# Sample-token query broadcast for the cached-key scores: diagonal multiply and ones-matmul replaced by a transpose, a small DRAM bounce and a broadcast DMA

A Trainium2 kernel in raw Bass, reviewed for correctness before it was run.

## The reference

~~~python
import math, functools
import jax, jax.numpy as jnp
from jax import lax
import numpy as np
D_MODEL = 1024
BATCH = 1
SEQ = 1024
DEPTH = 2
DEC_BATCH = 8
DEC_SEQ = 1
PAST_LEN = 1024
PAGE_SIZE = 128
MIX_W = D_MODEL
POOL_W = MIX_W // 2
POOL_WINDOWS = (2, 4, 8, 16)
POOL_GROUPS = len(POOL_WINDOWS)
POOL_GC = POOL_W // POOL_GROUPS
POOL_HIST = max(POOL_WINDOWS) - 1
ATTN_W = MIX_W - POOL_W
HEAD_DIM = 64
VDIM = 2 * HEAD_DIM
N_HEADS = ATTN_W // VDIM
IN_W = POOL_W + 3 * ATTN_W
D_FF = 2816
CONV_W = 3
ROPE_THETA = 10000.0
Q_BLOCK = 128
EPS = 1e-6
kernel_name = "hymba_pool_diffattn_convffn_step"
F32 = jnp.float32
def rms_norm(x, g):
    xf = x.astype(F32)
    y = xf * lax.rsqrt(jnp.mean(xf * xf, axis=-1, keepdims=True) + EPS)
    return (y * g.astype(F32)).astype(x.dtype)
def lambda_init(layer):
    return 0.8 - 0.6 * math.exp(-0.3 * layer)
def rope(x, pos):
    half = HEAD_DIM // 2
    inv = 1.0 / (ROPE_THETA ** (jnp.arange(half, dtype=F32) * (2.0 / HEAD_DIM)))
    ang = pos.astype(F32)[:, None] * inv[None, :]
    cos = jnp.cos(ang)[None, :, None, None, :]
    sin = jnp.sin(ang)[None, :, None, None, :]
    xf = x.astype(F32)
    x1, x2 = xf[..., :half], xf[..., half:]
    return jnp.concatenate([x1 * cos - x2 * sin, x2 * cos + x1 * sin], axis=-1).astype(x.dtype)
def pool_mixer(u, prev, pos, pool_w, pool_scale):
    B, T, _ = u.shape
    ext = jnp.concatenate([prev, u], axis=1)
    c = jnp.cumsum(ext.astype(F32), axis=1)
    c = jnp.concatenate([jnp.zeros((B, 1, POOL_W), F32), c], axis=1)
    cg = c.reshape(B, POOL_HIST + T + 1, POOL_GROUPS, POOL_GC)
    end = cg[:, POOL_HIST + 1:]
    means = []
    for g, w in enumerate(POOL_WINDOWS):
        start = cg[:, POOL_HIST + 1 - w: POOL_HIST + 1 - w + T, g]
        cnt = jnp.minimum(pos + 1, w).astype(F32)[None, :, None]
        means.append((end[:, :, g] - start) / cnt)
    mean = jnp.stack(means, axis=2)
    ug = u.astype(F32).reshape(B, T, POOL_GROUPS, POOL_GC)
    d = (mean - ug).astype(u.dtype)
    y = jnp.einsum('btgc,gcd->btgd', d, pool_w) * pool_scale.reshape(POOL_GROUPS, POOL_GC)
    return y.reshape(B, T, POOL_W), ext[:, -POOL_HIST:]
def diff_core(q, k, v, q_pos, k_pos, lam):
    s = jnp.einsum('bqhcd,bkhcd->bhcqk', q, k).astype(F32) * (HEAD_DIM ** -0.5)
    mask = k_pos[None, :] <= q_pos[:, None]
    s = jnp.where(mask, s, -jnp.inf)
    p = jax.nn.softmax(s, axis=-1)
    a = p[:, :, 0] - lam * p[:, :, 1]
    return jnp.einsum('bhqk,bkhe->bqhe', a.astype(v.dtype), v)
def prompt_attention(q, k, v, lam, *, pos):
    B, S = q.shape[0], q.shape[1]
    nb = S // Q_BLOCK
    qb = jnp.moveaxis(q.reshape(B, nb, Q_BLOCK, N_HEADS, 2, HEAD_DIM), 1, 0)
    pb = pos.reshape(nb, Q_BLOCK)
    ob = lax.map(lambda a: diff_core(a[0], k, v, a[1], pos, lam), (qb, pb))
    return jnp.moveaxis(ob, 0, 1).reshape(B, S, N_HEADS, VDIM)
def sample_attention(q, k, v, lam, *, pos, cache_k_l, cache_v_l, page_table):
    DB, T = q.shape[0], q.shape[1]
    past = page_table.shape[1] * cache_k_l.shape[1]
    k_past = cache_k_l[page_table].reshape(DB, past, N_HEADS, 2, HEAD_DIM)
    v_past = cache_v_l[page_table].reshape(DB, past, N_HEADS, VDIM)
    k_all = jnp.concatenate([k_past, k.astype(k_past.dtype)], axis=1)
    v_all = jnp.concatenate([v_past, v.astype(v_past.dtype)], axis=1)
    k_pos = jnp.arange(past + T, dtype=jnp.int32)
    return diff_core(q, k_all, v_all, pos, k_pos, lam)
def conv_ffn(h, prev, w_up, conv_w, conv_b, w_down):
    up = h @ w_up
    a, b = up[..., :D_FF], up[..., D_FF:]
    ext = jnp.concatenate([prev, a], axis=1)
    c = lax.conv_general_dilated(ext, conv_w[:, None, :].astype(ext.dtype), window_strides=(1,),
                                 padding='VALID', dimension_numbers=('NWC', 'WIO', 'NWC'),
                                 feature_group_count=D_FF) + conv_b
    return (jax.nn.silu(c) * b) @ w_down, ext[:, -(CONV_W - 1):]
def layer(x, pos, prev_pool, prev_conv, attend, lam_init, p):
    B, T, _ = x.shape
    h = rms_norm(x, p['norm1_g'])
    proj = h @ p['w_in']
    u = proj[..., :POOL_W]
    q = proj[..., POOL_W:POOL_W + ATTN_W].reshape(B, T, N_HEADS, 2, HEAD_DIM)
    k = proj[..., POOL_W + ATTN_W:POOL_W + 2 * ATTN_W].reshape(B, T, N_HEADS, 2, HEAD_DIM)
    v = proj[..., POOL_W + 2 * ATTN_W:].reshape(B, T, N_HEADS, VDIM)
    q, k = rope(q, pos), rope(k, pos)
    pool_y, new_pool = pool_mixer(u, prev_pool, pos, p['pool_w'], p['pool_scale'])
    lam = (jnp.exp(jnp.sum(p['lam_q1'].astype(F32) * p['lam_k1'].astype(F32)))
           - jnp.exp(jnp.sum(p['lam_q2'].astype(F32) * p['lam_k2'].astype(F32))) + lam_init)
    o = attend(q, k, v, lam)
    attn_y = (rms_norm(o, p['subln_g']) * (1.0 - lam_init)).reshape(B, T, ATTN_W)
    x = x + jnp.concatenate([pool_y, attn_y.astype(pool_y.dtype)], axis=-1) @ p['w_out']
    f, new_conv = conv_ffn(rms_norm(x, p['norm2_g']), prev_conv, p['w_up'], p['conv_w'],
                           p['conv_b'], p['w_down'])
    return x + f, k, v, new_pool, new_conv
def setup_inputs(seed: int = 0) -> dict:
    key = jax.random.key(seed)
    ks = jax.random.split(key, 24)
    n = lambda i, shape: jax.random.normal(ks[i], shape, F32)
    n_pages = PAST_LEN // PAGE_SIZE
    n_used = DEC_BATCH * n_pages
    n_pool = n_used + max(1, n_used // 4)
    page_table = jax.random.permutation(ks[0], n_pool)[:n_used].reshape(DEC_BATCH, n_pages).astype(jnp.int32)
    return {
        "x_prompt": n(1, (BATCH, SEQ, D_MODEL)),
        "x_sample": n(2, (DEC_BATCH, DEC_SEQ, D_MODEL)),
        "cache_k": n(3, (DEPTH, n_pool, PAGE_SIZE, N_HEADS, VDIM)),
        "cache_v": n(4, (DEPTH, n_pool, PAGE_SIZE, N_HEADS, VDIM)),
        "state_pool": n(5, (DEPTH, DEC_BATCH, POOL_HIST, POOL_W)),
        "state_conv": n(6, (DEPTH, DEC_BATCH, CONV_W - 1, D_FF)),
        "page_table": page_table,
        "norm1_g": 1.0 + 0.02 * n(7, (DEPTH, D_MODEL)),
        "w_in": n(8, (DEPTH, D_MODEL, IN_W)) * D_MODEL ** -0.5,
        "pool_w": n(9, (DEPTH, POOL_GROUPS, POOL_GC, POOL_GC)) * POOL_GC ** -0.5,
        "pool_scale": 1.0 + 0.1 * n(10, (DEPTH, POOL_W)),
        "lam_q1": 0.1 * n(11, (DEPTH, HEAD_DIM)),
        "lam_k1": 0.1 * n(12, (DEPTH, HEAD_DIM)),
        "lam_q2": 0.1 * n(13, (DEPTH, HEAD_DIM)),
        "lam_k2": 0.1 * n(14, (DEPTH, HEAD_DIM)),
        "subln_g": 1.0 + 0.02 * n(15, (DEPTH, VDIM)),
        "w_out": n(16, (DEPTH, MIX_W, D_MODEL)) * MIX_W ** -0.5,
        "norm2_g": 1.0 + 0.02 * n(17, (DEPTH, D_MODEL)),
        "w_up": n(18, (DEPTH, D_MODEL, 2 * D_FF)) * D_MODEL ** -0.5,
        "conv_w": n(19, (DEPTH, CONV_W, D_FF)) * CONV_W ** -0.5,
        "conv_b": 0.01 * n(20, (DEPTH, D_FF)),
        "w_down": n(21, (DEPTH, D_FF, D_MODEL)) * D_FF ** -0.5,
        "final_g": 1.0 + 0.02 * n(22, (D_MODEL,)),
    }
def reference(x_prompt, x_sample, cache_k, cache_v, state_pool, state_conv, page_table,
              norm1_g, w_in, pool_w, pool_scale, lam_q1, lam_k1, lam_q2, lam_k2, subln_g,
              w_out, norm2_g, w_up, conv_w, conv_b, w_down, final_g):
    B, S, _ = x_prompt.shape
    DB, T, _ = x_sample.shape
    past = page_table.shape[1] * cache_k.shape[2]
    pos_p = jnp.arange(S, dtype=jnp.int32)
    pos_s = past + jnp.arange(T, dtype=jnp.int32)
    xp, xs = x_prompt, x_sample
    kp_l, vp_l, poolp_l, convp_l = [], [], [], []
    ks_l, vs_l, pools_l, convs_l = [], [], [], []
    for l in range(DEPTH):
        p = dict(norm1_g=norm1_g[l], w_in=w_in[l], pool_w=pool_w[l], pool_scale=pool_scale[l],
                 lam_q1=lam_q1[l], lam_k1=lam_k1[l], lam_q2=lam_q2[l], lam_k2=lam_k2[l],
                 subln_g=subln_g[l], w_out=w_out[l], norm2_g=norm2_g[l], w_up=w_up[l],
                 conv_w=conv_w[l], conv_b=conv_b[l], w_down=w_down[l])
        li = lambda_init(l)
        xp, kp, vp, poolp, convp = layer(
            xp, pos_p, jnp.zeros((B, POOL_HIST, POOL_W), xp.dtype),
            jnp.zeros((B, CONV_W - 1, D_FF), xp.dtype),
            functools.partial(prompt_attention, pos=pos_p), li, p)
        xs, ksn, vsn, pools, convs = layer(
            xs, pos_s, state_pool[l], state_conv[l],
            functools.partial(sample_attention, pos=pos_s, cache_k_l=cache_k[l],
                              cache_v_l=cache_v[l], page_table=page_table), li, p)
        kp_l.append(kp.reshape(B, S // PAGE_SIZE, PAGE_SIZE, N_HEADS, VDIM))
        vp_l.append(vp.reshape(B, S // PAGE_SIZE, PAGE_SIZE, N_HEADS, VDIM))
        poolp_l.append(poolp)
        convp_l.append(convp)
        ks_l.append(ksn.reshape(DB, T, N_HEADS, VDIM))
        vs_l.append(vsn)
        pools_l.append(pools)
        convs_l.append(convs)
    y_prompt = rms_norm(xp, final_g)
    y_sample = rms_norm(xs, final_g)
    k_new_prompt = jnp.stack(kp_l)
    v_new_prompt = jnp.stack(vp_l)
    pool_new_prompt = jnp.stack(poolp_l)
    conv_new_prompt = jnp.stack(convp_l)
    k_new_sample = jnp.stack(ks_l)
    v_new_sample = jnp.stack(vs_l)
    pool_new_sample = jnp.stack(pools_l)
    conv_new_sample = jnp.stack(convs_l)
    return (y_prompt, y_sample, k_new_prompt, v_new_prompt, pool_new_prompt, conv_new_prompt,
            k_new_sample, v_new_sample, pool_new_sample, conv_new_sample)
_drawn_inputs = setup_inputs
def setup_inputs(seed=0):
    import zlib
    import numpy as np
    out = dict(_drawn_inputs(seed))
    spreads = {}
    factors = {'subln_g': 4.849, 'conv_b': 21.941, 'final_g': 8.065, 'norm2_g': 2.806}
    for name, (base, spread) in spreads.items():
        noise = np.random.default_rng([zlib.crc32(name.encode()), seed]).standard_normal(out[name].shape)
        drawn = base * np.exp(spread * noise) if base else spread * noise
        out[name] = __import__('jax').numpy.asarray(drawn.astype(out[name].dtype))
    for name, factor in factors.items():
        out[name] = (out[name] * factor).astype(out[name].dtype)
    return out
~~~

## The kernel before

This version passed the check below.

Parts that the change does not touch are left out, as marked.

~~~python
import math
from contextlib import ExitStack
import numpy as np
import concourse.bass as bass
from concourse import mybir
F32 = mybir.dt.float32
F32R = mybir.dt.float32r
I32 = mybir.dt.int32
BF16 = mybir.dt.bfloat16
ALU = mybir.AluOpType
ACT = mybir.ActivationFunctionType
AX_X = mybir.AxisListType.X
P = 128
D_MODEL, SEQ, DEPTH, DEC_BATCH = 1024, 1024, 2, 8
PAST_LEN, PAGE_SIZE = 1024, 128
N_PAGES = PAST_LEN // PAGE_SIZE
RUN = 8
GROUPS = PAGE_SIZE // RUN
assert GROUPS * N_PAGES == P and RUN == N_PAGES
POOL_W, POOL_WINDOWS, POOL_HIST = 512, (2, 4, 8, 16), 15
N_HEADS, HEAD_DIM = 4, 64
VDIM = 2 * HEAD_DIM
D_FF = 2816
EPS = 1e-6
ROPE_THETA = 10000.0
MASKED = 2.0 ** 100
T = SEQ + DEC_BATCH
NT = 3
TW = T // NT
KC = D_MODEL // P
FC = D_FF // P
QT_N = SEQ // P
T_ORDER = (0, 2, 1)
PAIRS = KC // 2
PARTS = [(a, min(P, TW - a)) for a in range(0, TW, P)]
CONV_TAPS = 3
SLOTS = 3
U_K, U_Q, U_V = (lambda h: 4 + 3 * h), (lambda h: 5 + 3 * h), (lambda h: 6 + 3 * h)
U_O, U_Z, U_FFN = 16, 24, 25
U_LAYER = U_FFN + 3 * FC
CHUNKS, RAW_CHUNKS, CHUNK_AT = 6, 3, 18
R_LAYER = U_LAYER + RAW_CHUNKS
ORDER = [7, 0, 6, 1, 5, 2, 4, 3]
FILL = [30, 36, 24, 34, 22, 32, 18, 20]
FILL_OUT = [18, 66, 66, 74, 66, 74, 66, 54]
FILL_TAIL = 20
SLICE, SLICE_OUT = 3 * KC, 3 * (KC - 1)
assert sum(FILL) == 9 * SLICE and sum(FILL_OUT) + FILL_TAIL == KC * NT * SLICE_OUT
RING_U = (2, 5, 0, 3, 1, 4)
# ... lines 50 to 60 left out
CON = {}
# ... lines 62 to 67 left out
CON_W = sum(w for _, w in CON.values())
CON_SMALL = CON["cos"][0]
PAR = {}
# ... lines 71 to 73 left out
PAR_W = sum(n for _, n in PAR.values())
def constants():
# ... lines 76 to 82 left out
    put("rowsel", np.tile(np.eye(8), (2, 1)), slice(0, 16))
# ... lines 84 to 102 left out
    put("cos", np.tile(cos, (4, 1)))
    put("sin", np.concatenate([-sin, sin, -sin, sin]))
    return c
def hybrid_decoder_kernel(nc, x_prompt, x_sample, cache_k, cache_v, state_pool, state_conv, page_table, norm1_g, w_in,
# ... lines 107 to 110 left out
    with ExitStack() as ctx:
        SBUF_AT = [16512]
# ... lines 113 to 119 left out
        def sem(name):
            return ctx.enter_context(nc.semaphore(name))
# ... lines 122 to 124 left out
        LO_END = SBUF_AT[0]
# ... lines 126 to 144 left out
        ARENA_AT = SBUF_AT[0]
# ... lines 146 to 185 left out
        bank = ctx.enter_context(nc.psum_tensor("bank", [P, 8, 512], F32))
# ... lines 187 to 196 left out
        y_spilled, o_spilled = sem("y_spilled"), [sem("o0_spilled"), sem("o1_spilled")]
        bank_full = [sem(f"bank{b}_full") for b in range(8)]
        bank_free = [sem(f"bank{b}_free") for b in range(8)]
        fg_full, fg_free = [sem("ffn0_full"), sem("ffn1_full")], [sem("ffn0_free"), sem("ffn1_free")]
        w_hi_done, w_lo_done = sem("w_hi_done"), sem("w_lo_done")
        chunk_hi, chunk_lo = sem("chunk_hi_done"), sem("chunk_lo_done")
        chunk_in = [sem(f"chunk{c}_landed") for c in range(RAW_CHUNKS, CHUNKS)]
        sq_done, sum_done, hi_done, lo_done = sem("sq_done"), sem("square_sums"), sem("act_hi_done"), sem("act_lo_done")
        norm_rs, norm_diag = sem("norm_rs"), sem("norm_diag")
        d_done, y_sent, roped, qk_done, diag_done = (sem("pool_d_done"), sem("y_done"), sem("roped"),
                                                     sem("self_scores"), sem("diag_done"))
        k_mul, k_red = sem("k_multiplied"), sem("k_reduced")
        att_bias, exp1_done, eps_done, att_sq, att_rms = (sem("att_bias"), sem("exp1_done"), sem("att_eps"),
                                                          sem("att_squares"), sem("att_rms"))
        mix_hi_done, rms_sum = sem("mix_hi_done"), sem("rms_sum")
        soft_bias, soft_exp, soft_sel = sem("soft_bias"), sem("soft_exp_done"), sem("soft_sel")
        idx_ready, par_ready = sem("idx_ready"), sem("par_ready")
        ext_done, taps0, tap1, conv_done = sem("ext_done"), sem("tap2_done"), sem("tap1_done"), sem("conv_done")
        silu_done, scaled_done, g_hi_done, g_lo_done = (sem("silu_done"), sem("gate_scaled"), sem("gate_hi_done"),
                                                        sem("gate_lo_done"))
        dve_step, act_step, lam_sum, lam_exp = sem("dve_step"), sem("act_step"), sem("lam_sum"), sem("lam_exp")
        y_done, acc_done = sem("y_scaled"), sem("acc_done")
        def c_(name, rows=slice(None)):
            a, w = CON[name]
            return con[rows, a:a + w]
# ... lines 222 to 229 left out
        ident, ones = c_("ident"), c_("ones")
        cos, sin = c_("cos"), c_("sin")
        def cols(t):
            return slice(t * TW, (t + 1) * TW)
        def tile_of(i):
            return cols(T_ORDER[i])
        def block_of(n):
            return (SEQ, DEC_BATCH) if n == QT_N else (ORDER[n] * P, P)
        u_hist = [u[:, 1039:1167].rearrange("p (b j) -> p b j", b=8) for u in u_ext]
        ks_out, conv_out = rows_out[64:72, :], rows_out[96:122, :]
        qk8, comp8 = small[:, 0:8], small[:, 8:24].rearrange("p (c b) -> p c b", c=2)
        sel8, diag8 = small[0:16, 24:32], small[0:16, 32:40]
        soft_m, soft_l, ss8 = small[0:16, 40:41], small[0:16, 41:42], small[0:8, 42:43]
        neg_lam = [lam[:, 10 + l:11 + l] for l in range(DEPTH)]
        def turn_of(it, n):
            if it % N_HEADS == N_HEADS - 1 and n >= QT_N - 1:
                return 2 * QT_N - 1 - n
            return n
        USES, USE = [0] * 8, {}
        def claim(pe, name, b):
            USE[name] = (b, USES[b])
            if USES[b]:
# ... lines 252 to 266 left out
        F_USES = 2 + 10 * (FC - 1) + 1 + NT * PAIRS - 1
# ... lines 268 to 274 left out
        def grp(p):
            return bank[:, 3 * p:3 * p + 3, 0:TW]
        def tiles(ap):
            return ap.rearrange("p (a b) -> p a b", a=NT)
        T6_FFN, T7_FFN = [0] * DEPTH, [0] * DEPTH
# ... lines 280 to 306 left out
                f_full(eng, ffn_use(l, 0, n - U_FFN - 1))
        def chunk_buf(l, c):
            if c < RAW_CHUNKS:
                return w_raw[:, raw_chunk(l, c) % SLOTS, :]
            return (rot, k_buf[0], v_T[:, 0:T], q_buf[0])[c - RAW_CHUNKS]
        def slot_of(l, n):
            return (l * U_LAYER + n) % SLOTS
        N_POOL = cache_k.shape[0] // (DEPTH * N_HEADS * GROUPS)
        spill = nc.dram_tensor("mix_spill", [CHUNKS, P, T], F32).ap()
        def page_landed(eng, it, n):
            eng.wait_ge(page_in[n % 4], (it * 4 + n // 4 + 1) * 16)
        block = ctx.enter_context(nc.Block())
        @block.tensor
        def _(pe):
            def unit_ready(l, n, i=0):
                pe.wait_ge(w_lo_done, l * U_LAYER + n + 1 + i)
            def w_of(w, l, n, k):
                return w[:, slot_of(l, n), k * P:(k + 1) * P]
            pe.wait_ge(table_in, 16)
# ... lines 326 to 347 left out
            def spread(ni, i):
                b = claim(pe, ("spread", ni, i), 7)
                pe.wait_ge(norm_diag, (ni * NT + i) * 2 + 2)
                pe.matmul(bank[:, b, 0:TW], ones, rb[:, tile_of(i)], start=True, stop=True).then_inc(bank_full[b], 1)
            def two_by_tile(ni, l, units, out):
                for i in range(NT):
# ... lines 354 to 406 left out
            def y_part(l, h, banks):
                for t in range(NT):
                    b = claim(pe, ("y", l, h, t), next(banks))
                    if t == 0:
                        pe.wait_ge(d_done, l * N_HEADS + h + 1)
                        if h == 0:
                            pe.wait_ge(pw_in, (l + 1) * 16)
                    pe.matmul(bank[:, b, 0:TW], pw[:, h * P:(h + 1) * P], pool_d[h][:, cols(t)],
                              start=True, stop=True).then_inc(bank_full[b], 1)
            def turn_k(it, r, b):
                claim(pe, ("kt", it, r), b)
                if r == 0:
                    pe.wait_ge(roped, it * 2 + 1)
                k = k_buf[it % 2]
                for a in range(4):
                    i = 4 * r + a
                    ins = pe.transpose(bank[:, b, a * P:(a + 1) * P], k[:, i * P:(i + 1) * P], ident)
                ins.then_inc(bank_full[b], 1)
            def small_k(it):
                b = claim(pe, ("ks", it), 6)
                pe.transpose(bank[0:8, b, 0:P], k_buf[it % 2][:, SEQ:T], ident).then_inc(bank_full[b], 1)
            def spread_q(it, n, b):
                claim(pe, ("qb", it, n), b)
                pe.wait_ge(diag_done, it + 1)
                pe.matmul(bank[:, b, :], ones, bq[:, n * 512:(n + 1) * 512], start=True, stop=True
                          ).then_inc(bank_full[b], 1)
            def scores(it, s):
                i = ORDER[s]
                q, k = q_buf[it % 2], k_buf[it % 2]
                for c in range(2):
                    claim(pe, ("s", it, s, c), 2 + 2 * c)
                if s == 0:
                    pe.wait_ge(roped, it * 2 + 2)
                halves = [(2 + 2 * c, slice(c * HEAD_DIM, (c + 1) * HEAD_DIM)) for c in range(2)]
                for n, at in enumerate(range(0, i * P, 512)):
# ... lines 442 to 469 left out
            def turn_out(it, n):
                b = claim(pe, ("to", it, n), 6)
                if n == QT_N:
                    freed(pe, ("so", it))
                    pe.transpose(bank[:, b, 0:8], o_norm8, ident[0:8, 0:8]).then_inc(bank_full[b], 1)
                else:
                    freed(pe, ("o", it, n))
                    pe.transpose(bank[:, b, 0:P], o_norm, ident).then_inc(bank_full[b], 1)
            def turn_v(it, r, b):
                claim(pe, ("vt", it, r), b)
# ... lines 480 to 539 left out
            for l in range(DEPTH):
# ... lines 541 to 578 left out
                b = claim(pe, ("rsv", l), 6)
                for t in range(QT_N):
                    pe.matmul(bank[:, b, t:t + 1], rb[:, t * P:(t + 1) * P], ident[:, 0:1], start=True, stop=True)
                pe.matmul(bank[0:16, b, QT_N:QT_N + 1], rb16[:, :], ident[:, 0:1], start=True, stop=True
                          ).then_inc(bank_full[b], 1)
                it = l * N_HEADS
                turn_k(it, 0, 7)
                turn_k(it, 1, 6)
                whole(U_V(0))
                spread_q(it, 0, 6)
                spread_q(it, 1, 7)
                small_k(it)
                for b in (3, 5):
                    idle(pe, b)
                scores(it, 0)
                banks = ring((0, 1))
                for h in range(N_HEADS):
                    it = l * N_HEADS + h
                    final = h == N_HEADS - 1
                    if final:
# ... lines 599 to 601 left out
                        fill = slices(l, [("in", u(h + 1), t) for u in (U_K, U_Q, U_V) for t in range(NT)], banks)
                        counts = FILL
                    for s in range(QT_N):
                        part = third(s, counts)
                        if s + 1 < QT_N:
                            scores(it, s + 1)
                        elif not final:
                            scores(it + 1, 0)
                        turn_p(it, s, 0)
                        take(fill, part)
                        if len(rounds(ORDER[s])) > 1:
                            turn_p(it, s, 1)
                        take(fill, part)
                        if s >= 1:
                            turn_out(it, s - 1)
                        elif h:
                            turn_out(it - 1, QT_N - 1)
                        if s == 0:
                            turn_v(it, 0, 7)
# ... lines 621 to 623 left out
                                turn_out(it - 1, QT_N)
                        if s == 4:
                            turn_sample_scores(it)
                        if s == 5:
                            sample_weights(it)
                            if not final:
                                turn_k(it + 1, 0, 6)
                                turn_k(it + 1, 1, 7)
                        if s == 7 and not final:
                            spread_q(it + 1, 0, 6)
                            spread_q(it + 1, 1, 7)
                            small_k(it + 1)
                        if final and s == 0:
                            weigh(it, s)
                        take(fill, counts[s] - 2 * part)
                        if s in (5, 6):
                            sample_values(it, s - 5)
                        if s == 7:
                            sample_out(it, next(banks))
                        if not (final and s == 0):
# ... lines 644 to 747 left out
        def _(sp):
# ... lines 749 to 776 left out
            def load_chunk(l, c):
# ... lines 778 to 786 left out
                else:
                    if c == RAW_CHUNKS:
                        sp.wait_ge(roped, 2 * it + 2)
                    elif c == RAW_CHUNKS + 1:
                        full(sp, ("s", it - 1, QT_N - 1, 1))
# ... lines 792 to 796 left out
            def rotate(it, n):
                l, h = it // N_HEADS, it % N_HEADS
                if n == 0:
                    if it:
                        sp.wait_ge(roped, it * 2)
                    if h == 0:
                        sp.wait_ge(d_done, (l + 1) * N_HEADS)
                        if l:
                            sp.wait_ge(chunk_lo, l * (CHUNKS + 1))
                else:
                    sp.wait_ge(roped, it * 2 + 1)
                for t in range(NT):
                    freed(sp, ("g", l, (U_K, U_Q)[n](h), t))
                src = (k_buf, q_buf)[n][it % 2]
                for a in range(4):
                    to = 32 * (a ^ 1)
                    sp.dma_start(rot[to:to + 32, :], src[32 * a:32 * a + 32, :]).then_inc(rot_in, 16)
            def store_k(it):
                l, h = it // N_HEADS, it % N_HEADS
                for r in range(2):
                    freed(sp, ("kt", it, r))
                sp.dma_start(k_new_prompt[l, 0, :, :, h, :].rearrange("t p d -> p t d"), k_tok).then_inc(k_out_s, 16)
            def store_small_k(it):
                l, h = it // N_HEADS, it % N_HEADS
                freed(sp, ("ks", it))
                sp.dma_start(k_new_sample[l, :, 0, h, :], ks_out).then_inc(ks_out_s, 16)
            def store_v(it):
                l, h = it // N_HEADS, it % N_HEADS
                for r in range(2):
                    freed(sp, ("vt", it, r))
                sp.dma_start(v_new_prompt[l, 0, :, :, h, :].rearrange("t p d -> p t d"), v_tok).then_inc(v_out_s, 16)
                freed(sp, ("vs", it))
# ... lines 829 to 833 left out
            def spill_out(it):
                for m in range(QT_N + 1):
                    freed(sp, ("to", it, m))
                sp.dma_start(spill[N_HEADS + it % N_HEADS], q_buf[it % 2]).then_inc(o_spilled[it % N_HEADS], 16)
            def store_u(l):
                freed(sp, ("ut", l))
# ... lines 840 to 845 left out
            for l in range(DEPTH):
# ... lines 847 to 850 left out
                def load_k(h):
# ... lines 852 to 855 left out
                    else:
                        load_chunk(l, 1)
                def load_q(h):
                    if h < N_HEADS:
                        load_unit(l, U_Q(h), w_in[l, 4 + h])
# ... lines 861 to 879 left out
                it = l * N_HEADS
                rotate(it, 0)
                for h in (1, 2, 3):
                    spill_y(l, h)
                store_u(l)
                load_k(2)
                rotate(it, 1)
                store_k(it)
                load_q(2)
                store_small_k(it)
                for h in range(N_HEADS - 1):
                    it = l * N_HEADS + h
                    store_v(it)
                    if 1 <= h:
                        spill_out(it - 1)
                    load_v(h + 2)
                    rotate(it + 1, 0)
                    rotate(it + 1, 1)
                    load_k(h + 3)
                    store_k(it + 1)
                    load_q(h + 3)
                    if h == N_HEADS - 2:
                        load_chunk(l, 3)
                        load_chunk(l, 4)
                    store_small_k(it + 1)
                store_v(it + 1)
                load_chunk(l, 5)
                for m in range(2, KC):
                    load_out(l, m)
                load_last(l)
                def load_rows(c):
                    if not (isinstance(c, int) and c == 0):
                        sp.wait_ge(bank_full[6], T6_FFN[l] + c)
                    elif l:
# ... lines 914 to 925 left out
                if l + 1 < DEPTH:
                    sp.wait_ge(roped, 2 * N_HEADS * (l + 1))
                    sp.dma_start(con[:, CON_SMALL:CON_W], table[:, CON_SMALL:CON_W]).then_inc(rope_in, 16)
                    load_state(l + 1)
# ... lines 930 to 936 left out
        def _(pool):
# ... lines 938 to 952 left out
            def power(ni, i):
                freed(pool, ("sums", ni, i))
                at = nrs[:, i * len(PARTS):(i + 1) * len(PARTS)]
                pool.tensor_tensor(at, at, neghalf.broadcast_to([P, len(PARTS)]), ALU.pow).then_inc(norm_rs, 1)
            def rms(it, n):
                pool.wait_ge(att_sq, it * (QT_N + 1) + turn_of(it, n) + 1)
# ... lines 959 to 967 left out
            def load(it, n):
# ... lines 969 to 974 left out
                        full(pool, ("sv", it - 1, 1))
                elif n < DEC_BATCH + 4:
                    pool.wait_ge(k_red, it * DEC_BATCH + n - 3)
                else:
                    full(pool, ("sv", it, 0))
                pool.indirect_dma_start(page[:, n % 4, :, :].rearrange("p t d -> p (t d)"), None, cache,
                                        bass.IndirectOffsetOnAxis(idx[:, it, b:b + 1], 0)).then_inc(page_in[n % 4], 16)
            def k_product(it, b):
                page_landed(pool, it, b)
                freed(pool, ("qb", it, 1))
                kp = page[:, b % 4, :, :]
                q_row = bq[:, None, b * P:(b + 1) * P].broadcast_to([P, N_PAGES, P])
                pool.tensor_tensor(kp, kp, q_row, ALU.mult).then_inc(k_mul, 1)
            for l in range(DEPTH):
                split_lo(l, 0)
                split_lo(l, 1)
                power(2 * l, 0)
                split_lo(l, 2)
                power(2 * l, 1)
# ... lines 994 to 1068 left out
        def _(act):
# ... lines 1070 to 1149 left out
            def raw(it, name, n, t, dst):
                l = it // N_HEADS
                b = full(act, ("g", l, n, t))
                act.activation(dst[:, cols(t)], bank[:, b, 0:TW], ACT.Copy).then_inc(bank_free[b], 1)
            def take_k(it, t):
                l, h = it // N_HEADS, it % N_HEADS
                raw(it, "k", U_K(h), t, k_buf[it % 2])
            def take_q(it, t):
                l, h = it // N_HEADS, it % N_HEADS
                if t == 0 and h == 0:
                    act.wait_ge(d_done, (l + 1) * N_HEADS)
                if t == 0 and h >= 2:
                    act.wait_ge(o_spilled[h - 2], 16 * (l + 1))
# ... lines 1163 to 1171 left out
            def take_k_tok(it):
                l, h = it // N_HEADS, it % N_HEADS
                for r in range(2):
                    b = full(act, ("kt", it, r))
                    if r == 0 and h == 0:
                        act.wait_ge(d_done, (l + 1) * N_HEADS)
                    act.activation(k_tok[:, 4 * r:4 * r + 4, :], bank[:, b, :].rearrange("p (a b) -> p a b", a=4), ACT.Copy
                                   ).then_inc(bank_free[b], 1)
            def take_small_k(it):
                l, h = it // N_HEADS, it % N_HEADS
                b = full(act, ("ks", it))
                if it:
                    act.wait_ge(ks_out_s, 16 * it)
                act.activation(ks_out, bank[0:8, b, 0:P], ACT.Copy).then_inc(bank_free[b], 1)
            def take_small_v(it):
                l, h = it // N_HEADS, it % N_HEADS
                b = full(act, ("vs", it))
                if it:
                    act.wait_ge(vs_out_s, 16 * it)
                act.activation(v_dup[:, :], bank[0:16, b, 0:P], ACT.Copy, scale=rsv[0:16, QT_N:QT_N + 1]
                               ).then_inc(bank_free[b], 1)
            def take_qb(it, n):
                b = full(act, ("qb", it, n))
                act.activation(bq[:, n * 512:(n + 1) * 512], bank[:, b, :], ACT.Copy).then_inc(bank_free[b], 1)
            def exps(it, s):
                width = (ORDER[s] + 1) * P
                b0, b1 = USE["s", it, s, 0][0], USE["s", it, s, 1][0]
                st = stat[:, s % 2, :]
                act.wait_ge(att_bias, it * 2 * QT_N + 2 * s + 1)
                act.activation(probs[s % 2][:, 0:width], flat(b0)[:, 0:width], ACT.Exp, bias=st[:, 0:1], scale=-1.0,
                               accum_out=st[:, 4:5]).then_inc(bank_free[b0], 1)
                act.wait_ge(att_bias, it * 2 * QT_N + 2 * s + 2)
                act.activation(flat(b1)[:, 0:width], flat(b1)[:, 0:width], ACT.Exp, bias=st[:, 1:2], scale=-1.0,
                               accum_out=st[:, 5:6]).then_inc(exp1_done, 1)
            def square(it, n):
                if n == QT_N:
                    b = full(act, ("so", it))
                    act.activation(rows_out[0:8, :], bank[0:8, b, 0:P], ACT.Square, accum_out=ss8).then_inc(att_sq, 1)
                else:
                    b = full(act, ("o", it, n))
                    act.activation(junk, bank[:, b, 0:P], ACT.Square, accum_out=stat[:, n % 2, 6:7]
                                   ).then_inc(att_sq, 1)
            def take_p(it, s, r):
                n = P * len(rounds(ORDER[s])[r])
                b = full(act, ("p", it, s, r))
                act.activation(a_T[:, r, 0:n], bank[:, b, 0:n], ACT.Copy).then_inc(bank_free[b], 1)
            def take_out(it, n):
                l, h = it // N_HEADS, it % N_HEADS
# ... lines 1220 to 1228 left out
            def take_sample_scores(it):
                for r in range(2):
                    b = full(act, ("ss", it, r))
                    act.activation(soft[:, 512 * r:512 * r + 512], bank[0:16, b, :], ACT.Copy).then_inc(bank_free[b], 1)
                b = full(act, ("ss", it, 2))
                act.activation(soft[:, PAST_LEN:PAST_LEN + 1], bank[0:16, b, 0:1], ACT.Copy).then_inc(bank_free[b], 1)
            def soft_exps(it):
                act.wait_ge(soft_bias, it + 1)
                act.activation(soft, soft, ACT.Exp, bias=soft_m, scale=-1.0, accum_out=soft_l).then_inc(soft_exp, 1)
            def take_weights(it):
                b = full(act, ("sw", it))
                act.activation(wts, bank[:, b, 0:64], ACT.Copy).then_inc(bank_free[b], 1)
            def take_values(it, half):
                b = full(act, ("sv", it, half))
                act.activation((parts_a, parts_b[:, :])[half], bank[:, b, 0:P], ACT.Copy).then_inc(bank_free[b], 1)
            def chunk_high(l, c):
                if c == 0:
# ... lines 1246 to 1259 left out
            def take_u_rows(l):
                b = full(act, ("ut", l))
                freed(act, ("state", l))
                act.activation(u_rows[0:POOL_HIST, :], bank[0:POOL_HIST, b, :], ACT.Copy).then_inc(bank_free[b], 1)
                b = full(act, ("us", l))
                act.activation(u_rows[32:40, :], bank[0:8, b, :], ACT.Copy).then_inc(bank_free[b], 1)
            for l in range(DEPTH):
                def added_down(i, j):
# ... lines 1268 to 1295 left out
                    take_q(it, t)
                b = full(act, ("rsv", l))
                step(act.activation(rsv[:, 0:QT_N], bank[:, b, 0:QT_N], ACT.Copy))
                act.activation(rsv[0:16, QT_N:QT_N + 1], bank[0:16, b, QT_N:QT_N + 1], ACT.Copy
                               ).then_inc(bank_free[b], 1)
                take_k_tok(it)
                split_hi(l, U_Q(1))
                for t in range(NT):
                    take_v(it, t)
                for n in range(2):
                    take_qb(it, n)
                take_small_k(it)
                act.wait_ge(y_spilled, 16 * N_HEADS * (l + 1))
                exps(it, 0)
                for h in range(N_HEADS):
                    it = l * N_HEADS + h
                    final = h == N_HEADS - 1
                    for s in range(QT_N):
                        after = (it, s + 1) if s + 1 < QT_N else (it + 1, 0)
                        if s >= 1:
                            square(it, s - 1)
                        elif h:
                            square(it - 1, QT_N - 1)
                            square(it - 1, QT_N)
                        take_p(it, s, 0)
                        if s + 1 < QT_N or not final:
                            exps(*after)
                        if final and s == 0:
                            for c in range(3):
                                chunk_high(l, c)
                        if len(rounds(ORDER[s])) > 1:
                            take_p(it, s, 1)
                        if not final:
                            for n in slices_in(s, FILL, SLICE, 0):
                                (take_k, take_q, take_v)[n // NT](it + 1, n % NT)
# ... lines 1331 to 1341 left out
                            split_hi(l, U_V(h + 1))
                        if s == 4:
                            take_sample_scores(it)
                            soft_exps(it)
                        if s == 5:
                            take_weights(it)
                            if not final:
                                take_k_tok(it + 1)
                        if s == 7 and not final:
                            for n in range(2):
                                take_qb(it + 1, n)
                            take_small_k(it + 1)
                        if final:
                            for n in slices_in(s, FILL_OUT, NT * SLICE_OUT):
                                split_hi(l, U_O + SLOTS + n)
                        else:
                            for n in slices_in(s, FILL, SLICE, 1):
                                (take_k, take_q, take_v)[n // NT](it + 1, n % NT)
                            if s in (3, 5):
                                split_hi(l, (U_K, U_Q)[s // 5](h + 2))
# ... lines 1362 to 1388 left out
                def silu(c):
# ... lines 1390 to 1392 left out
                    act.activation(gate[:, 0:SEQ], conv_c[:, 0:SEQ], ACT.Silu)
                    act.activation(gate[:, SEQ:T], conv_c[:, 1026:1048:3], ACT.Silu).then_inc(silu_done, 1)
                def store_conv(c):
                    act.wait_ge(bank_full[7], T7_FFN[l] + c + 1)
                    if not (isinstance(c, int) and l * FC + c == 0):
                        act.wait_ge(conv_out_s, (l * FC + c) * 48)
                    act.activation(conv_out, bank[0:26, 7, 0:P], ACT.Copy).then_inc(bank_free[7], 1)
                    act.wait_ge(bank_free[7], T7_FFN[l] + c + 1)
                    act.dma_start(conv_new_prompt[l, 0, :, sl(c * P, P)], conv_out[0:2, :]).then_inc(conv_out_s, 16)
                    for j in range(2):
                        act.dma_start(conv_new_sample[l, :, j, sl(c * P, P)], rows_out[99 + j:122:3, :]
# ... lines 1404 to 1448 left out
        def _(dve):
# ... lines 1450 to 1561 left out
            def rope_sum(dst):
                dve.wait_ge(dve_step, step.n)
                dve.tensor_tensor(dst, dst, rot, ALU.add).then_inc(roped, 1)
            def rope_k(it):
                rope(it, 0, k_buf[it % 2], None)
                rope_sum(k_buf[it % 2])
            def rope_q_parts(it):
                rope(it, 1, q_buf[it % 2], -(HEAD_DIM ** -0.5))
            def rope_q_sum(it):
                q = q_buf[it % 2]
                rope_sum(q)
                dve.wait_ge(roped, it * 2 + 2)
                step.then(dve.tensor_tensor(qk8, q[:, SEQ:T], k_buf[it % 2][:, SEQ:T], ALU.mult))
                dve.tensor_tensor(comp8, qk8[:, None, :].broadcast_to([P, 2, 8]),
                                  c_("compsel").rearrange("p (c a) -> p c a", a=1).broadcast_to([P, 2, 8]),
                                  ALU.mult).then_inc(qk_done, 1)
            def diag_q(it):
                l, h = it // N_HEADS, it % N_HEADS
                if h:
                    full(dve, ("sw", it - 1))
                else:
                    full(dve, ("rsv", l))
                dve.tensor_tensor(bq[:, 0:1024].rearrange("p (b f) -> p b f", b=8),
                                  ident[:, None, :].broadcast_to([P, 8, P]),
                                  q_buf[it % 2][:, SEQ:T].rearrange("p (b a) -> p b a", a=1).broadcast_to([P, 8, P]),
                                  ALU.mult).then_inc(diag_done, 1)
            def pooled(l):
                rows = (tile_of(0), tile_of(1), tile_of(2))
                def take_u(h, tiles_):
                    ue = u_ext[h % 2]
                    if tiles_[0] == 0:
                        if h == 0:
                            freed(dve, ("state", l))
                            if l:
                                dve.wait_ge(k_out_s, 16 * N_HEADS * l)
# ... lines 1597 to 1599 left out
                        else:
                            dve.wait_ge(d_done, l * N_HEADS + h - 1)
                        step(dve.tensor_copy(u_hist[h % 2][:, :, 0:POOL_HIST], hist[:, h, :, :]))
                    for i in tiles_:
# ... lines 1604 to 1615 left out
                def pool(h):
# ... lines 1617 to 1635 left out
                    step.then(dve.tensor_tensor(d[:, 0:16], src[:, 15:31], c_at("poolhead", h * 16, 16), ALU.mult))
                    dve.tensor_tensor(d[:, 0:16], d[:, 0:16], ue[:, 15:31], ALU.subtract).then_inc(d_done, 1)
                take_u(0, (0,))
                yield
# ... lines 1640 to 1689 left out
            def k_sum(it, b):
                dve.wait_ge(k_mul, it * DEC_BATCH + b + 1)
                src = page[:, b % 4, :, :].rearrange("p j (c d) -> p j c d", c=2)
                dve.tensor_reduce(s_score[:, :, b, :].rearrange("p c j -> p j c"), src, AX_X, ALU.add
# ... lines 1694 to 1707 left out
            def soft_weights(it):
# ... lines 1709 to 1711 left out
                step.then(dve.tensor_scalar(sel8, c_("rowsel", slice(0, 16)), soft_l, lam[0:16, 8 + l:9 + l], ALU.mult,
                                            ALU.mult))
                dve.tensor_scalar(diag8, sel8, soft[:, PAST_LEN:PAST_LEN + 1], None, ALU.mult).then_inc(soft_sel, 1)
            def add_out(l, n):
                m, t = divmod(n, NT)
# ... lines 1717 to 1723 left out
            for l in range(DEPTH):
# ... lines 1725 to 1729 left out
                        dve.tensor_tensor(rows, grp(u[0])[:, 0:2, :], rows, ALU.add).then_inc(fg_free[u[0]], 1)
                pool = pooled(l)
                for _ in norm(2 * l, lambda k: p_at("norm1_g", l, k), add_down):
                    next(pool)
                next(pool, None)
                it = l * N_HEADS
                rope_k(it)
                rope_q_parts(it)
                rope_q_sum(it)
                diag_q(it)
                maxima(it, 0)
                combine(it, 0)
                for h in range(N_HEADS):
                    it = l * N_HEADS + h
                    final = h == N_HEADS - 1
                    for s in range(QT_N):
                        after = (it, s + 1) if s + 1 < QT_N else (it + 1, 0)
                        follows = s + 1 < QT_N or not final
                        if follows:
# ... lines 1749 to 1772 left out
                        if s == 4:
                            if not final:
                                rope_k(it + 1)
                            soft_max(it)
                        if final:
                            for n in slices_in(s, FILL_OUT, SLICE_OUT, 1):
                                add_out(l, n)
                        elif s == 6:
                            rope_q_sum(it + 1)
                            diag_q(it + 1)
                it = l * N_HEADS + N_HEADS - 1
                normalise(it, QT_N)
                for n in range(sum(FILL_OUT) // SLICE_OUT, KC * NT):
                    add_out(l, n)
                mix_low(l, QT_N)
                normalise(it, QT_N - 1)
                def add_z(i, j):
                    if i == 1 and j == 0:
                        mix_low(l, QT_N - 1)
# ... lines 1792 to 1873 left out
_INS = ["x_prompt", "x_sample", "cache_k", "cache_v", "state_pool", "state_conv", "page_table", "norm1_g", "w_in",
        "pool_w", "pool_scale", "lam_q1", "lam_k1", "lam_q2", "lam_k2", "subln_g", "w_out", "norm2_g", "w_up",
        "conv_w", "conv_b", "w_down", "final_g"]
_OUTS = [(1, SEQ, D_MODEL), (DEC_BATCH, 1, D_MODEL), (DEPTH, 1, SEQ // PAGE_SIZE, PAGE_SIZE, N_HEADS, VDIM),
# ... lines 1878 to 1893 left out
def kernel(**inputs):
# ... lines 1895 to 1898 left out
    args = [nc.dram_tensor(name, a.shape, mybir.dt.from_np(a.dtype), kind="ExternalInput").ap()
            for name, a in arrays.items()]
    args += [nc.dram_tensor(f"out_{i}", shape, F32, kind="ExternalOutput").ap() for i, shape in enumerate(_OUTS)]
# ... lines 1902 to 1905 left out
~~~

## The change

The cached-key product on GpSimd needs each head's eight sample queries replicated on all 128 partitions in `bq`. The old path built a diagonal on VectorE, spread it with two fp32 matmuls through banks 6 and 7, and copied it back with ScalarE. The new path transposes the eight query columns once into bank 6, copies the [8, 128] result to `q_out`, stores it to the DRAM scratch `q_rows`, and reads it back with a partition-broadcast DMA. This takes work off VectorE, TensorE and ScalarE, and moves the query transpose earlier in step 7.

~~~diff
--- before.py
+++ after.py
@@ -202,10 +202,10 @@
         chunk_hi, chunk_lo = sem("chunk_hi_done"), sem("chunk_lo_done")
         chunk_in = [sem(f"chunk{c}_landed") for c in range(RAW_CHUNKS, CHUNKS)]
         sq_done, sum_done, hi_done, lo_done = sem("sq_done"), sem("square_sums"), sem("act_hi_done"), sem("act_lo_done")
         norm_rs, norm_diag = sem("norm_rs"), sem("norm_diag")
-        d_done, y_sent, roped, qk_done, diag_done = (sem("pool_d_done"), sem("y_done"), sem("roped"),
-                                                     sem("self_scores"), sem("diag_done"))
+        d_done, y_sent, roped, qk_done = (sem("pool_d_done"), sem("y_done"), sem("roped"), sem("self_scores"))
+        q_spilled, q_spread = sem("q_spilled"), sem("q_spread")
         k_mul, k_red = sem("k_multiplied"), sem("k_reduced")
         att_bias, exp1_done, eps_done, att_sq, att_rms = (sem("att_bias"), sem("exp1_done"), sem("att_eps"),
                                                           sem("att_squares"), sem("att_rms"))
         mix_hi_done, rms_sum = sem("mix_hi_done"), sem("rms_sum")
@@ -235,9 +235,9 @@
             return cols(T_ORDER[i])
         def block_of(n):
             return (SEQ, DEC_BATCH) if n == QT_N else (ORDER[n] * P, P)
         u_hist = [u[:, 1039:1167].rearrange("p (b j) -> p b j", b=8) for u in u_ext]
-        ks_out, conv_out = rows_out[64:72, :], rows_out[96:122, :]
+        q_out, ks_out, conv_out = rows_out[32:40, :], rows_out[64:72, :], rows_out[96:122, :]
         qk8, comp8 = small[:, 0:8], small[:, 8:24].rearrange("p (c b) -> p c b", c=2)
         sel8, diag8 = small[0:16, 24:32], small[0:16, 32:40]
         soft_m, soft_l, ss8 = small[0:16, 40:41], small[0:16, 41:42], small[0:8, 42:43]
         neg_lam = [lam[:, 10 + l:11 + l] for l in range(DEPTH)]
@@ -312,8 +312,9 @@
         def slot_of(l, n):
             return (l * U_LAYER + n) % SLOTS
         N_POOL = cache_k.shape[0] // (DEPTH * N_HEADS * GROUPS)
         spill = nc.dram_tensor("mix_spill", [CHUNKS, P, T], F32).ap()
+        q_rows = nc.dram_tensor("q_rows", [DEC_BATCH, P], F32).ap()
         def page_landed(eng, it, n):
             eng.wait_ge(page_in[n % 4], (it * 4 + n // 4 + 1) * 16)
         block = ctx.enter_context(nc.Block())
         @block.tensor
@@ -424,13 +425,12 @@
                 ins.then_inc(bank_full[b], 1)
             def small_k(it):
                 b = claim(pe, ("ks", it), 6)
                 pe.transpose(bank[0:8, b, 0:P], k_buf[it % 2][:, SEQ:T], ident).then_inc(bank_full[b], 1)
-            def spread_q(it, n, b):
-                claim(pe, ("qb", it, n), b)
-                pe.wait_ge(diag_done, it + 1)
-                pe.matmul(bank[:, b, :], ones, bq[:, n * 512:(n + 1) * 512], start=True, stop=True
-                          ).then_inc(bank_full[b], 1)
+            def small_q(it):
+                b = claim(pe, ("qs", it), 6)
+                pe.wait_ge(roped, it * 2 + 2)
+                pe.transpose(bank[0:8, b, 0:P], q_buf[it % 2][:, SEQ:T], ident).then_inc(bank_full[b], 1)
             def scores(it, s):
                 i = ORDER[s]
                 q, k = q_buf[it % 2], k_buf[it % 2]
                 for c in range(2):
@@ -584,10 +584,9 @@
                 it = l * N_HEADS
                 turn_k(it, 0, 7)
                 turn_k(it, 1, 6)
                 whole(U_V(0))
-                spread_q(it, 0, 6)
-                spread_q(it, 1, 7)
+                small_q(it)
                 small_k(it)
                 for b in (3, 5):
                     idle(pe, b)
                 scores(it, 0)
@@ -607,8 +606,10 @@
                             scores(it, s + 1)
                         elif not final:
                             scores(it + 1, 0)
                         turn_p(it, s, 0)
+                        if s == 7 and not final:
+                            small_q(it + 1)
                         take(fill, part)
                         if len(rounds(ORDER[s])) > 1:
                             turn_p(it, s, 1)
                         take(fill, part)
@@ -629,10 +630,8 @@
                             if not final:
                                 turn_k(it + 1, 0, 6)
                                 turn_k(it + 1, 1, 7)
                         if s == 7 and not final:
-                            spread_q(it + 1, 0, 6)
-                            spread_q(it + 1, 1, 7)
                             small_k(it + 1)
                         if final and s == 0:
                             weigh(it, s)
                         take(fill, counts[s] - 2 * part)
@@ -815,8 +814,22 @@
                 l, h = it // N_HEADS, it % N_HEADS
                 for r in range(2):
                     freed(sp, ("kt", it, r))
                 sp.dma_start(k_new_prompt[l, 0, :, :, h, :].rearrange("t p d -> p t d"), k_tok).then_inc(k_out_s, 16)
+            def spread_q(it):
+                l, h = it // N_HEADS, it % N_HEADS
+                freed(sp, ("qs", it))
+                if it:
+                    sp.wait_ge(q_spread, 16 * it)
+                sp.dma_start(q_rows, q_out).then_inc(q_spilled, 16)
+                if h:
+                    full(sp, ("sw", it - 1))
+                else:
+                    full(sp, ("rsv", l))
+                    sp.wait_ge(d_done, (l + 1) * N_HEADS)
+                sp.wait_ge(q_spilled, 16 * (it + 1))
+                sp.dma_start(bq[:, 0:1024], q_rows.rearrange("b d -> (b d)").rearrange("(a n) -> a n", a=1)
+                             .broadcast_to([P, 1024])).then_inc(q_spread, 16)
             def store_small_k(it):
                 l, h = it // N_HEADS, it % N_HEADS
                 freed(sp, ("ks", it))
                 sp.dma_start(k_new_sample[l, :, 0, h, :], ks_out).then_inc(ks_out_s, 16)
@@ -885,8 +898,9 @@
                 load_k(2)
                 rotate(it, 1)
                 store_k(it)
                 load_q(2)
+                spread_q(it)
                 store_small_k(it)
                 for h in range(N_HEADS - 1):
                     it = l * N_HEADS + h
                     store_v(it)
@@ -896,12 +910,13 @@
                     rotate(it + 1, 0)
                     rotate(it + 1, 1)
                     load_k(h + 3)
                     store_k(it + 1)
-                    load_q(h + 3)
                     if h == N_HEADS - 2:
                         load_chunk(l, 3)
                         load_chunk(l, 4)
+                    spread_q(it + 1)
+                    load_q(h + 3)
                     store_small_k(it + 1)
                 store_v(it + 1)
                 load_chunk(l, 5)
                 for m in range(2, KC):
@@ -980,9 +995,9 @@
                 pool.indirect_dma_start(page[:, n % 4, :, :].rearrange("p t d -> p (t d)"), None, cache,
                                         bass.IndirectOffsetOnAxis(idx[:, it, b:b + 1], 0)).then_inc(page_in[n % 4], 16)
             def k_product(it, b):
                 page_landed(pool, it, b)
-                freed(pool, ("qb", it, 1))
+                pool.wait_ge(q_spread, (it + 1) * 16)
                 kp = page[:, b % 4, :, :]
                 q_row = bq[:, None, b * P:(b + 1) * P].broadcast_to([P, N_PAGES, P])
                 pool.tensor_tensor(kp, kp, q_row, ALU.mult).then_inc(k_mul, 1)
             for l in range(DEPTH):
@@ -1189,11 +1204,13 @@
                 if it:
                     act.wait_ge(vs_out_s, 16 * it)
                 act.activation(v_dup[:, :], bank[0:16, b, 0:P], ACT.Copy, scale=rsv[0:16, QT_N:QT_N + 1]
                                ).then_inc(bank_free[b], 1)
-            def take_qb(it, n):
-                b = full(act, ("qb", it, n))
-                act.activation(bq[:, n * 512:(n + 1) * 512], bank[:, b, :], ACT.Copy).then_inc(bank_free[b], 1)
+            def take_small_q(it):
+                b = full(act, ("qs", it))
+                if it:
+                    act.wait_ge(q_spilled, 16 * it)
+                act.activation(q_out, bank[0:8, b, 0:P], ACT.Copy).then_inc(bank_free[b], 1)
             def exps(it, s):
                 width = (ORDER[s] + 1) * P
                 b0, b1 = USE["s", it, s, 0][0], USE["s", it, s, 1][0]
                 st = stat[:, s % 2, :]
@@ -1301,10 +1318,9 @@
                 take_k_tok(it)
                 split_hi(l, U_Q(1))
                 for t in range(NT):
                     take_v(it, t)
-                for n in range(2):
-                    take_qb(it, n)
+                take_small_q(it)
                 take_small_k(it)
                 act.wait_ge(y_spilled, 16 * N_HEADS * (l + 1))
                 exps(it, 0)
                 for h in range(N_HEADS):
@@ -1317,8 +1333,10 @@
                         elif h:
                             square(it - 1, QT_N - 1)
                             square(it - 1, QT_N)
                         take_p(it, s, 0)
+                        if s == 7 and not final:
+                            take_small_q(it + 1)
                         if s + 1 < QT_N or not final:
                             exps(*after)
                         if final and s == 0:
                             for c in range(3):
@@ -1347,10 +1365,8 @@
                             take_weights(it)
                             if not final:
                                 take_k_tok(it + 1)
                         if s == 7 and not final:
-                            for n in range(2):
-                                take_qb(it + 1, n)
                             take_small_k(it + 1)
                         if final:
                             for n in slices_in(s, FILL_OUT, NT * SLICE_OUT):
                                 split_hi(l, U_O + SLOTS + n)
@@ -1574,18 +1590,8 @@
                 step.then(dve.tensor_tensor(qk8, q[:, SEQ:T], k_buf[it % 2][:, SEQ:T], ALU.mult))
                 dve.tensor_tensor(comp8, qk8[:, None, :].broadcast_to([P, 2, 8]),
                                   c_("compsel").rearrange("p (c a) -> p c a", a=1).broadcast_to([P, 2, 8]),
                                   ALU.mult).then_inc(qk_done, 1)
-            def diag_q(it):
-                l, h = it // N_HEADS, it % N_HEADS
-                if h:
-                    full(dve, ("sw", it - 1))
-                else:
-                    full(dve, ("rsv", l))
-                dve.tensor_tensor(bq[:, 0:1024].rearrange("p (b f) -> p b f", b=8),
-                                  ident[:, None, :].broadcast_to([P, 8, P]),
-                                  q_buf[it % 2][:, SEQ:T].rearrange("p (b a) -> p b a", a=1).broadcast_to([P, 8, P]),
-                                  ALU.mult).then_inc(diag_done, 1)
             def pooled(l):
                 rows = (tile_of(0), tile_of(1), tile_of(2))
                 def take_u(h, tiles_):
                     ue = u_ext[h % 2]
@@ -1735,9 +1741,8 @@
                 it = l * N_HEADS
                 rope_k(it)
                 rope_q_parts(it)
                 rope_q_sum(it)
-                diag_q(it)
                 maxima(it, 0)
                 combine(it, 0)
                 for h in range(N_HEADS):
                     it = l * N_HEADS + h
@@ -1778,9 +1783,8 @@
                             for n in slices_in(s, FILL_OUT, SLICE_OUT, 1):
                                 add_out(l, n)
                         elif s == 6:
                             rope_q_sum(it + 1)
-                            diag_q(it + 1)
                 it = l * N_HEADS + N_HEADS - 1
                 normalise(it, QT_N)
                 for n in range(sum(FILL_OUT) // SLICE_OUT, KC * NT):
                     add_out(l, n)
~~~

## The check

The check is the build for the chip, then a run in the instruction-level simulator with its race detector on. The run must end, and the outputs must be finite and agree with the reference within bounds. The ways it can end:

A. it passes
B. a data race: two accesses to the same memory (SBUF, PSUM or DRAM) that nothing orders, a PSUM bank conflict among them
C. a semaphore race: a wait that different increments can meet, or an increment or clear that is not ordered with a wait and can change what the wait sees
D. deadlock or hang: instructions wait on each other for ever, whether the build finds the cycle, the simulator stops, or the run times out
E. NaN or inf turns up in an output or on the way
F. wrong values: finite, but they differ from the reference by more than the check allows
G. a read of memory that was never written or still holds another tile's data, or an access out of bounds
H. the build refuses the kernel: no space, an operand or instruction that the hardware rules do not allow, or a check of the builder such as low-precision accumulation
I. the chip stops the program with an error

## The review, before the run

**Layout and values.** `small_q` gives `bank[f-row b] = q_buf[f, SEQ+b]` as [8, 128]. Flattening `q_rows` gives column `b*128+f`, which is what `bq[:, None, b * P:(b + 1) * P]` expects. The rotated and scaled q is used, because `small_q` waits `roped, it * 2 + 2`. The transpose has the same form as `small_k`, so precision is not at risk. All 8x128 words are written before they are read, and all 1024 columns of `bq` are filled.

**`q_out` (`rows_out[32:40]`).** ScalarE writes it after `q_spilled, 16 * it`, so the previous store has finished reading. SP reads it after `freed(sp, ("qs", it))`. The slice starts on a quadrant and is disjoint from the visible users 0:8, 64:72 and 96:122.

**`q_rows` (DRAM).** The store waits `q_spread, 16 * it`, the end of the previous broadcast read. The broadcast waits `q_spilled, 16 * (it + 1)`. The Trainium skill's DMA page says queue order alone does not order dependent DMAs; both directions have full-count waits here.

**Semaphore counts.** Each head adds exactly 16 to `q_spilled` and 16 to `q_spread`, eight heads in all. At most one DMA per semaphore is in flight. The next `q_spread` increment needs `("sw", it)`, or the next layer's `("rsv", l)`. Both come after GpSimd has passed its wait for `(it + 1) * 16`.

**`bq` reuse.** Products of head it-1 read `bq`, then `k_red`, the sample scores, the softmax and `sw` follow. `full(sp, ("sw", it - 1))` therefore covers those readers, and also a softmax buffer sharing the bytes. At layer start, `rsv` covers TensorE's reads of norm data. SP also inherits VectorE's history through `roped`, TensorE, ScalarE and `freed("qs")`, and it adds `d_done`. That is at least the ordering the removed `diag_q` had. GpSimd's read waits for the full `q_spread` count.

**Bank 6.** At step 7 TensorE now issues `small_q`, `turn_out(it, 6)`, `small_k`. ScalarE drains `take_small_q`, the output block, `take_small_k`, which is the same order. The claim in `small_q` needs bank 6's earlier uses drained before ScalarE's `take_small_q` in step 7. `take_k_tok` in step 5 already requires prompt draining of the output block. A sample-value tile in bank 6 drained in step 7 would block, but its bank is not shown. Bank 7 simply loses uses; counts come from `claim`.

**Progress.** `take_small_q(it + 1)` sits before `exps(it + 1, 0)`. TensorE reaches `small_q` straight after `turn_p(it, 7, 0)`, which ScalarE has just consumed. `scores(it + 1, 0)` already waited for the same `roped` value. No cycle appears there.

**Least trusted place.** GpSimd now depends on SP's program order. In the loop, `spread_q(it + 1)` follows `load_v(h + 2)` and `load_k(h + 3)`, which need GpSimd's low splits of V(h+1) and K(h+2). Those units are split by ScalarE by step 3, well before q is transposed in step 7. `load_q(h + 3)` was moved after `spread_q`, so the Q(h+2) split is not on the path.

At layer start `load_q(2)` still precedes `spread_q(it)`. Unit 11 reuses the slot of unit 8, so GpSimd must split Q(1) before its first `k_product`. ScalarE splits Q(1) before any q row is taken, so a mirrored GpSimd order is safe; that order is not visible.

For h = 2, `load_q(5)` moves behind two chunk loads. The relative order of the raw-slot loads stays the same, and its consumer is in the final head, so this closes.

**Build.** The zero-stride DRAM source is a plain DMA with 4 KiB rows. The visible data path is fp32, so no cast is needed. The semaphore count rises by one.

Chances: A 0.70, B 0.08, C 0.03, D 0.11, E 0.01, F 0.03, G 0.01, H 0.03, I 0.00.
Forecast: A

## The result

The version passed the check. It also gave the right result on a Trainium2 chip.

## Why

The change swaps an on-chip path for a chain over four engines and a DRAM scratch. It holds because every handoff has a wait of its own. No earlier try and no run with a part left out is shown, so every slip below is reasoned from the code and not run.

**The DRAM bounce.** `q_rows` is one buffer for all eight heads. Its read is ordered after its write by `sp.wait_ge(q_spilled, 16 * (it + 1))`. The next head's write is ordered after that read by `sp.wait_ge(q_spread, 16 * it)`. Both are full counts, since each head adds 16 once. Dropping the first wait because SP issues both transfers would leave the broadcast free to read old rows.

**`q_out`.** ScalarE overwrites it only after `act.wait_ge(q_spilled, 16 * it)`. SP reads it only after `freed(sp, ("qs", it))`. The first wait states this order directly. Data flow also gives it: the weights of head `it - 1`, which ScalarE takes earlier, depend on products that waited for `q_spread`, and SP issued that broadcast after its wait on the store.

**`bq`.** GpSimd reads it after `pool.wait_ge(q_spread, (it + 1) * 16)`. Within a layer, SP overwrites it only after `full(sp, ("sw", it - 1))`. The weights of head `it - 1` depend on its reduced scores, and so on the products that read `bq`. At the start of a layer that test becomes `("rsv", l)` plus `sp.wait_ge(d_done, (l + 1) * N_HEADS)`. The old writer, `diag_q`, ran on VectorE after the pooling work; SP gets that order from waits. `rotate(it, 0)`, earlier in SP's own order, already waits for the same `d_done` value when `h == 0`, so the added wait states the need at the write and adds no new order.

**Bank 6 in step 7.** On TensorE, `small_q(it + 1)` stands straight after `turn_p(it, s, 0)`, ahead of `turn_out(it, s - 1)` and `small_k(it + 1)`. On ScalarE, `take_small_q(it + 1)` stands straight after `take_p(it, s, 0)`, ahead of `take_small_k(it + 1)`. The two orders match as far as they are printed.

Suppose `small_q` had been placed after `turn_out(it, s - 1)`, with ScalarE unchanged and its output copy later in step 7. TensorE would then stand at `small_q`, waiting for bank 6, held by the output block. ScalarE would stand at `take_small_q`, waiting for `small_q`, with the copy that frees the bank behind it. Neither could move. Not run; the place of that copy is in omitted lines.

**The extra wait adds no cycle.** In step 7, `scores(it + 1, 0)`, earlier in TensorE's order, already waits for the `roped` value that `small_q(it + 1)` needs. At the start of a layer `small_q(it)` stands ahead of `scores(it, 0)`, but it replaces `spread_q`, whose `diag_done` wait came after the same sum.

**SP's order.** `spread_q(it + 1)` now precedes `load_q(h + 3)`, so the load's slot wait cannot delay the query. For h = 2 it also stands behind `load_chunk(l, 3)` and `load_chunk(l, 4)`. The printed waits there are `roped, 2 * it + 2` and `full(sp, ("s", it - 1, QT_N - 1, 1))`. If `it` names the last head there, the first is what `small_q` itself needs, and the second is met by scores issued in step 6, one step before `small_q`.

**Values.** The transpose puts query b in row b. The flattened row gives column `b*128+f`, which `b * P:(b + 1) * P` slices. The old path summed one value with 127 zeros, so in exact arithmetic both carry the same numbers to the product.

Not settled by the printed lines: GpSimd's order of splits and products, and all users of `rows_out`. The pass shows that these hold in the tested run, not which line makes them hold.

## On a chip

This version also gave the right result on a Trainium2 chip. What a simulator pass alone leaves open is how the store to `q_rows` and the broadcast that follows it land: by the Trainium skill's page "DMA: Bandwidth & Descriptors" only the full semaphore count says that data has landed, and the code waits for that count in both directions. One chip result does not cover every DMA timing.

## The review in hindsight

The forecast was right. The deciding step was to pair each reuse with a wait: `q_out` with `q_spilled, 16 * it`, `q_rows` with `q_spread, 16 * it`, `bq` with `sw` or `rsv` and `d_done`. After that came the comparison of TensorE's and ScalarE's order on bank 6.

Two steps were thinner than they read. "Those units are split by ScalarE by step 3" is printed for K(h+2), but the condition for `split_hi(l, U_V(h + 1))` is omitted, so for V it was inference.

For h = 2 the review examined only `load_q(5)` moving "behind two chunk loads". It did not ask whether `spread_q(it + 1)`, which also stands behind those loads, could be blocked by their waits. The printed `roped` wait and the `("s", it - 1, QT_N - 1, 1)` wait were enough to ask it, and they point to no cycle.

## What to carry to other kernels

When a buffer's writer moves from a compute engine to a DMA queue, list what the waits earlier in the old engine's program order already covered and find a wait for each item, looking also at waits that already stand earlier in the new queue, as the one for `d_done` in `rotate` does here. For a bounce through DRAM, check the full-count wait in both directions: read after write, and the next write after the read. When a shared PSUM bank gains a use, compare the producer's issue order with the consumer's drain order, and check every wait that stands ahead of the new DMA in its queue.
